# A change to a kernel

A Trainium2 kernel in raw Bass. Each change is traced through the code before it is run; then its result is given, and at the end why.

## The inputs

From the reference program:

~~~python
D_MODEL = 1024
BATCH = 1
SEQ = 512
DEPTH = 2
GRID_W = 64
Q_BLOCK = 128
ROPE_THETA = 10000.0
EPS = 1e-6
GQA_HEADS = 8
GQA_KV_HEADS = 2
GQA_GROUP = GQA_HEADS // GQA_KV_HEADS
GQA_HEAD_DIM = 64
GQA_WIDTH = GQA_HEADS * GQA_HEAD_DIM
GQA_KV_WIDTH = GQA_KV_HEADS * GQA_HEAD_DIM
MLA_HEADS = 8
MLA_Q_RANK = 256
MLA_KV_RANK = 128
MLA_NOPE_DIM = 64
MLA_ROPE_DIM = 32
MLA_V_DIM = 64
MLA_QK_DIM = MLA_NOPE_DIM + MLA_ROPE_DIM
MLA_WIDTH = MLA_HEADS * MLA_V_DIM
MIX_WIDTH = GQA_WIDTH + MLA_WIDTH
IN_SIZES = (GQA_WIDTH, GQA_KV_WIDTH, GQA_KV_WIDTH, MLA_Q_RANK, MLA_KV_RANK + MLA_ROPE_DIM)
IN_WIDTH = sum(IN_SIZES)
IN_OFFSETS = tuple(int(v) for v in np.cumsum(IN_SIZES)[:-1])
MEM_TOKENS = 256
MEM_HEADS = 4
MEM_HEAD_DIM = 128
MEM_WIDTH = MEM_HEADS * MEM_HEAD_DIM
N_EXPERTS = 16
EXPERT_FF = 512
EC_CAPACITY_FACTOR = 2
CHUNK = 64
D_MIX = D_MODEL
A_WIDTH = D_MIX // 4
A_HEADS = 4
A_HEAD_DIM = A_WIDTH // A_HEADS
A_BLOCK = 128
POOL_WINDOWS = (2, 4, 8, 16)
def setup_inputs(seed=0):
    out = dict(first_inputs(seed))
    for name, value in second_inputs(seed + 1).items():
        if name != "x":
            out[name + "_2"] = value
    return out
def setup_inputs(seed=0):
    import zlib
    import numpy as np
    out = dict(_drawn_inputs(seed))
    spreads = {}
    factors = {'ln_mem': 7.04, 'ln_mem_kv': 4.555, 'a_vnorm_g_2': 4.468, 'conv_b_2': 2.714}
    for name, (base, spread) in spreads.items():
        noise = np.random.default_rng([zlib.crc32(name.encode()), seed]).standard_normal(out[name].shape)
        drawn = base * np.exp(spread * noise) if base else spread * noise
        out[name] = __import__('jax').numpy.asarray(drawn.astype(out[name].dtype))
    for name, factor in factors.items():
        out[name] = (out[name] * factor).astype(out[name].dtype)
    return out
~~~

## The kernel

This version passes the check below. Parts that the changes do not touch are left out, as marked.

~~~python
from contextlib import ExitStack
import concourse.bass as bass
from concourse import mybir
F32 = mybir.dt.float32
F32R = mybir.dt.float32r
ALU = mybir.AluOpType
ACT = mybir.ActivationFunctionType
AX = mybir.AxisListType
EPS = 1e-6
KB = 1024
NT = 4
D = 1024
# ... lines 13 to 32 left out
    def mark(self, *keys):
        self.n += self.step
        for k in keys:
            self.val[k] = self.n
        return self.sem, self.step
    def point(self, *key):
        self.val[key] = self.n
    def at(self, *key):
        assert not self.strict or key in self.val, key
        return self.sem, self.val.get(key, 0)
    def free(self, b, n):
        return self.sem, self.val.get(("free", b, n), 0)
# ... lines 45 to 47 left out
    def wait_ge(self, sem, value):
        if self.seen.get(id(sem), 0) < value:
            self.eng.wait_ge(sem, value)
            self.seen[id(sem)] = value
# ... lines 52 to 57 left out
SEQ = dict(mix=(4, 0, 1, 2, 3, 5, 6, 7), mem=(0, 1, 2, 3))
# ... lines 59 to 64 left out
class Order:
# ... lines 66 to 75 left out
    def do(self, *step):
        self.steps.append(step)
    def take(self):
        b = min((b for b in self.banks if not b["held"]), key=lambda b: b["since"])
        b["held"] = True
        b["n"] += 1
        return b["i"], b["n"] - 1
    def drop(self, u):
        b = self.banks[u[0]]
        assert b["held"] and b["n"] - 1 == u[1]
        self.turn += 1
        b["held"], b["since"] = False, self.turn
# ... lines 88 to 94 left out
    def load(self, after=None):
# ... lines 96 to 140 left out
    def tm(self, src, K, ntile, out, before={}):
# ... lines 142 to 159 left out
    def om(self, src, K, h, out, before={}):
# ... lines 161 to 185 left out
    def scale(self, ns, between=lambda: None):
        if ns != 6:
            u = self.take()
            self.do("nstat", ns, u)
# ... lines 190 to 199 left out
    def head(self, ns, s, scaled=True):
# ... lines 201 to 211 left out
        self.scale(ns, third)
# ... lines 213 to 387 left out
    def memory(self, l):
# ... lines 389 to 398 left out
        self.scale(ns, lambda: key(2))
# ... lines 400 to 468 left out
        self.do("point", "mem_out", l)
        for j in range(34, 38):
            self.do("eload", l, j, ("mem_out",))
    def moe(self, l):
        self.do("point", "moe", l)
        n = 192
        self.eload, self.ecur = NS + 3, 0
        def used(i):
            if place(i) >= NS:
                return
            if self.eload < n:
                self.do("eload", l, self.eload, ("chunk", i))
                self.eload += 1
            elif 3 <= place(i) < 3 + NSTAGE:
                self.limit = NCH
                self.load(("echunk", l, i))
        i, u = self.fm(("moe", l), None)
        assert self.split == self.cur == self.limit
        self.do("point", "router", l)
        u2 = self.take()
        self.do("nstat", 3 * l + 2, u2)
        self.drop(u2)
        for j in (*range(16, 22), 13, *range(38, 41)):
            self.do("eload", l, j, ("router",))
        self.do("logits", l, u, i)
        self.drop(u)
        u = self.take()
        self.do("lg_turn", l, u)
        self.do("softmax0", l, u)
        self.drop(u)
        parts = [(m, half) for m in range(NT) for half in range(2)]
        def xtok(k):
            for m, half in parts[:k]:
                u = self.take()
                self.do("xtok", l, m, half, u)
                self.drop(u)
                if half:
                    self.do("xstore", l, m)
            del parts[:k]
        xtok(1)
        self.do("exp", l)
        xtok(3)
# ... lines 511 to 516 stand in the diff
        self.do("topk", l, u, u2)
        self.drop(u)
        self.drop(u2)
        u2 = self.take()
        self.do("count", l, u2)
        self.drop(u2)
        def choose(j):
            self.do("select", l, j)
            u = self.take()
            self.do("gate", l, j, u)
            self.drop(u)
            if j < 2:
                self.do("fetch", l, j)
        def turn_x(j):
            for h in range(2):
                u = self.take()
                self.do("xT", l, j, h, u)
                self.drop(u)
            if 0 < j < 7:
                self.do("fetch", l, j + 1)
# ... lines 537 to 542 stand in the diff
                    choose(4 * j + kc)
                for o, u in enumerate((G, U)):
                    a = self.ecur
                    self.ecur += 2
                    self.do("expert1", l, j, kc, o, u, a)
                    used(a)
                    used(a + 1)
            self.do("act", l, j, G, U)
            self.drop(G)
            self.drop(U)
        def tact(j):
            u = self.take()
            self.do("tact", l, j, u)
            self.drop(u)
        def down(j, ks=(0, 1, 2, 3), hs=(0, 1)):
            if 0 in ks and 0 in hs:
                self.Y = [self.take(), self.take()]
            for k in ks:
                a = self.ecur + 2 * k
                self.do("expert2", l, j, k, hs, self.Y, a)
                if 1 in hs:
                    used(a)
                    used(a + 1)
            if 3 in ks:
                for h in hs:
                    yout(j, h)
                if 1 in hs:
                    self.ecur += 8
        def yout(j, h):
            self.do("yout", l, j, h, self.Y[h])
            self.drop(self.Y[h])
        def scatter(j, between=None):
            for f in range(8):
                if f == 5 and between:
                    between()
                u = self.take()
                self.do("scatter", l, j, f, u)
                self.do("add", ("e", l, j), f, u, ("scatter", l, j, f))
                self.drop(u)
# ... lines 582 to 589 stand in the diff
            if j > 1:
                scatter(j - 2)
            if j:
                self.do("selT", l, j - 1)
            if 0 < j < 6:
                down(j - 1)
        down(5, (0, 1, 2))
        tact(6)
        down(5, (3,))
        down(6, (0, 1))
        scatter(5)
        self.do("selT", l, 6)
        down(6, (2, 3))
        gate_up(7)
        self.do("rope_load", l)
        scatter(6, lambda: tact(7))
        self.do("selT", l, 7)
        down(7, (0, 1))
        down(7, (2, 3), (0,))
        self.do_split()
        down(7, (2, 3), (1,))
        self.do_split()
        self.do("point", "experts", l)
        scatter(7)
    def mixer2(self, l):
        s = ("mix2", l)
        self.do("point", "mixer2", l)
        ns = 6 + 2 * l
        self.rb = [(2, ("n", ns))]
        self.do("m2_load", l)
        ready = self.head(ns, s)
        self.do("m2_zero", l)
        self.yf, self.yt, self.pairs = [False] * 8, [False] * 8, 0
        def parts():
            for n in range(8):
                if self.yf[n] and not self.yt[n] and self.pairs > n // 2 - (n > 5):
                    self.do("part", l, n)
                    self.yt[n] = True
        def first():
            if ready:
                return ready.pop(0)
            i, u = self.fm(s, None)
            self.do("rs", ns, i, u, 128)
# ... lines 633 to 822 left out
def f(ap):
    return ap.bitcast(F32)
class Layout:
    def __init__(self, nc, ps, dram):
        self.ps, self.dram = ps, dram
        n = [0]
        def at(name, off, shape, dt=F32):
            n[0] += 1
            return nc.alloc_sbuf_tensor_at(f"{name}_{n[0]}", shape, dt, offset=B0 + off)
        def A(name, off, shape, dt=F32):
            return at(name, OA + off, shape, dt)
        def T(name, off, shape, dt=F32):
            return at(name, OT + off, shape, dt)
# ... lines 836 to 854 left out
        self.idx = at("idx", oc + 544, [128, 8], mybir.dt.uint32)
        self.gperm = at("gperm", oc + 576, [128, 16])
        oc += 640
        assert B0 + oc <= 229344, oc
        self.nsq = [T("nsq0", 0, [128, 512]), T("nsq1", 2 * KB, [128, 512])]
        self.nrow = T("nrow", 8 * KB, [128, 512])
        self.nacc = T("nacc", 10 * KB, [128, 512])
        Rx, Rm = A("Rx", 52 * KB, [128, 512]), T("Rm", 4 * KB, [128, 512])
        Rs = at("Rs", OC + 1408 + 4 * KB, [128, 512])
        self.R = [Rx, Rm, Rm, Rx, Rm, Rm, Rs, Rs, Rs, Rs]
# ... lines 865 to 886 left out
        slot = [OA + 76 * KB, OA + 80 * KB, OA + 84 * KB, OA + 44 * KB, OA + 48 * KB]
        self.raw = [at(f"raw{i}", o, [128, 512]) for i, o in enumerate(slot)]
        self.sq = [at(f"sq{i}", o + 2 * KB, [128, 512]) for i, o in enumerate(slot)]
        self.oT = A("oT", 0, [128, 8, 512])
        self.ygh = A("ygh", 16 * KB, [128, 4, 512], F32R)
        self.ygl = A("ygl", 24 * KB, [128, 4, 512], F32R)
        self.tmp = [T(f"tmp{i}", 2 * KB * i, [128, 512]) for i in range(6)]
        self.y1h = A("y1h", 8 * KB, [128, 4, 512], F32R)
        self.y1l = A("y1l", 0, [128, 4, 512], F32R)
        self.mq = at("mq", OH, [128, 8, 512])
        self.mk = at("mk", OH + 16 * KB, [128, 8, 512])
        Pr = [A(f"Pr{i}", (32, 42)[i] * KB, [128, 512]) for i in range(2)] + self.tmp[2:4]
        PT = [A(f"PT{i}", (60, 68, 34, 52)[i] * KB, [128, 4, 512]) for i in range(4)]
        self.mx = A("mx", 32 * KB, [128, 2, D])
        self.mj = A("mj", 40 * KB, [128, 2, D])
        self.mTh = A("mTh", 48 * KB, [128, 8, 256], F32R)
        self.mTl = A("mTl", 56 * KB, [128, 8, 256], F32R)
        self.moh = A("moh", 0, [128, 4, 512], F32R)
        self.mol = A("mol", 8 * KB, [128, 4, 512], F32R)
        self.qT = A("qT", 16 * KB, [128, 4, 512])
        self.kT = A("kT", 24 * KB, [128, 4, 256])
        self.mV = A("V", 28 * KB, [128, 2, 512])
        mPr = [A(f"mP{i}", 32 * KB + 2 * KB * i, [128, 2, 256]) for i in range(2)]
        mPT = [A(f"mPT{i}", 36 * KB + 4 * KB * i, [128, 2, 512]) for i in range(3)]
        self.Pr, self.PT = {"mix": Pr, "mem": mPr}, {"mix": PT, "mem": mPT}
        self.xtk = at("xtk", OH, [128, NT, D])
        self.xin = at("xin", OH, [128, 8, 128])
        self.hact = at("hact", OH + 4 * KB, [128, 512])
        self.eT = at("hT", OH + 6 * KB, [128, 4, 128])
        self.xr = at("xr", OH + 8 * KB, [128, D])
        self.eT = [self.eT] * 6 + [at("hT6", OH + 8 * KB, [128, 4, 128]), self.eT]
        self.Yh = at("Yh", OH + 12 * KB, [128, 1024], F32R)
        self.row = at("row", OH + 28 * KB, [128, 8, 64])
        self.SelT = at("SelT", OH + 30 * KB, [128, 512], F32R)
        self.Sel = T("Sel", 4 * KB, [128, 4, 256], F32R)
        self.Yl = T("Yl", 4 * KB, [128, 1024], F32R)
        self.th = T("th", 8 * KB, [128, 512])
        early = [A(f"ws{i}", (64 + 4 * i) * KB, [128, 1024]) for i in range(6)]
        wa = [A(f"wa{i}", 4 * i * KB, [128, 1024]) for i in range(16)]
        wr = [at(f"wr{i}", OWH + 4 * KB * i, [128, 1024]) for i in range(6)]
        wt = [at(f"wt{i}", OH + (16 + 4 * i) * KB, [128, 1024]) for i in range(3)] + [T("wt3", 0, [128, 1024])]
        wh = [at(f"wh{i}", OH + o * KB, [128, 1024]) for i, o in enumerate((28, 12, 4))]
# ... lines 929 to 934 stand in the diff
        self.mask = T("mask", 5 * KB, [128, 4, 16])
        self.aff = T("aff", 10 * KB, [128, 4, 16])
        self.posT = T("posT", 10 * KB + 256, [128, 4, 16])
        self.lg = T("lg", 10 * KB + 512, [128, 4, 16])
        self.affr = T("affr", 10 * KB + 768, [128, 4, 8, 8], F32R)
        self.m8 = T("m8", 11 * KB + 768, [16, 8])
        self.lgT = T("lgT", 6 * KB, [16, 512])
        self.Ar = [[A(f"Ar{i}_{j}", 5 * KB * i + 2 * (0, 1024, 1792, 2304)[j], [128, 512 - 128 * j]) for j in range(4)]
                   for i in range(2)]
        self.ps2 = [A(f"ps2{i}", 10 * KB + 2112 * i, [128, 528]) for i in range(2)]
        self.u = A("u", 16 * KB, [128, 2, 512])
        self.v = A("v", 20 * KB, [128, 2, 512])
        self.vtok = A("vtok", 24 * KB, [128, 4, 256])
        self.q = A("q", 28 * KB, [128, 4, 512])
        self.k = A("k", 36 * KB, [128, 4, 512])
        self.g = A("g", 44 * KB, [128, 4, 512])
        self.V = A("V", 52 * KB, [128, 4, 512])
        self.dt = A("dt", 60 * KB, [128, 8, 512])
        self.sg = A("sg", 76 * KB, [128, 4, 128])
        self.bias = A("bias", 78 * KB, [128, 2, 128])
        self.bw = A("bw", 79 * KB, [128, 2, 128])
        self.icnt = A("icnt", 80 * KB, [128, 2, 512])
        self.B64 = A("B64", 84 * KB, [128, 128])
        self.ysb = A("ysb", 84 * KB + 512, [128, 512])
        self.xb = [T(f"xb{i}", 2112 * i, [128, 528]) for i in range(2)]
        self.t2 = [T(f"t2{i}", 4224 + 2 * KB * i, [128, 512]) for i in range(3)]
        self.rt = [A(f"rt{i}", (16 + 2 * i) * KB, [128, 512]) for i in range(2)]
        self.y2h = [A(f"y2h{i}", o * KB, [128, 512], F32R) for i, o in enumerate((28, 36, 30, 38, 32, 40, 24, 26))]
        self.y2l = [A(f"y2l{i}", o * KB, [128, 512], F32R) for i, o in enumerate((16, 18, 80, 82, 44, 46, 48, 50))]
        self.inh = A("inh", 0, [128, 22, 512], F32R)
        self.inl = A("inl", 44 * KB, [128, 22, 512], F32R)
        self.t3 = [T(f"t3{i}", 2 * KB * i, [128, 512]) for i in range(6)]
        self.fg = T("fg", 0, [128, D])
        h8 = acts_of(self.hTh, self.hTl, 8)
        self.acts = {}
        for l in range(2):
            for s in ("mix", "mem", "moe", "mix2", "ffn"):
                self.acts[s, l] = h8
            self.acts["y2", l] = [(h[:, :], lo[:, :]) for h, lo in zip(self.y2h, self.y2l)]
            self.acts["mo", l] = acts_of(self.moh, self.mol, 4)
            self.acts["memkv", l] = acts_of(self.mTh, self.mTl, 8)
            self.acts["y", l] = acts_of(self.ygh, self.ygl, 4) + acts_of(self.y1h, self.y1l, 4)
# ... lines 977 to 987 left out
    def expert(self, l, i):
# ... lines 989 to 996 left out
        if r < 16:
            kc, s, e = r // 4, r // 2 % 2, r % 2
            return (wg, wu)[s][l, 2 * j + e, kc * 256:(kc + 1) * 256, :].rearrange("(p k) n -> p (k n)", p=128)
# ... lines 1000 to 1005 left out
NHEAD = dict(mix=2, mem=1)
# ... lines 1007 to 1019 left out
def vec1(M, l, n, k=0):
    c = l * NV1 + V1[n][0] + k
    return M.vecs[:, c:c + 1]
def vec2(M, l, n, k=0):
# ... lines 1024 to 1030 left out
def pe_program(eng, S, M, steps):
    q, pe = Queue(eng), eng
    def claim(u):
        b, n = u
        if n:
            q.wait_ge(*S.act.free(b, n - 1))
            q.wait_ge(*S.dve.free(b, n - 1))
        return M.ps[b]
    def warm(o, n):
        for _ in range(n):
            pe.matmul(o[:, 0:128], M.ident, M.ident, start=True, stop=True)
# ... lines 1042 to 1050 left out
    for name, *a in steps:
# ... lines 1052 to 1094 left out
        elif name == "nstat":
# ... lines 1096 to 1105 left out
            t.then_inc(*S.pe.mark(("nstat", ns)))
# ... lines 1107 to 1127 left out
        elif name == "om":
# ... lines 1129 to 1134 left out
            for kk in range(2):
                r = slice(kk * 512 + 128 * j, kk * 512 + 128 * j + 128)
# ... lines 1137 to 1232 left out
        elif name == "scores":
# ... lines 1234 to 1237 left out
            terms, v, scale = M.pair(kind, l, p, h)
# ... lines 1239 to 1324 left out
            t.then_inc(*S.pe.mark(("aff_turn", l)))
        elif name == "topk":
            l, u, u2 = a
            o = claim(u2)
            for r in range(7):
                q.wait_ge(*S.dve.at("round", l, r))
                warm(o, 5)
            q.wait_ge(*S.dve.at("topk", l))
            for m in range(NT):
                t = pe.transpose(o[:, m * 16:(m + 1) * 16], M.work[:, m * 128:(m + 1) * 128], M.ident[0:16, 0:16])
            t.then_inc(*S.pe.mark(("work_turn", l)))
        elif name == "count":
            l, u = a
            o = claim(u)
            mask = M.mask[:, :, :].rearrange("p m e -> p (m e)")
            q.wait_ge(*S.dve.at("upto", l))
            q.wait_ge(*S.pool.at("ones", l))
            q.wait_ge(*S.dve.at("mask", l))
            pe.matmul(o[:, 0:64], M.upto[:, :], mask, start=True, stop=False, skip_group_check=True)
            for m in range(1, NT):
                t = pe.matmul(o[:, 16 * m:64], M.ones[:, :], mask[:, 0:64 - 16 * m], start=False, stop=m == NT - 1,
                              skip_group_check=True)
            t.then_inc(*S.pe.mark(("count", l)))
        elif name == "xtok":
            l, m, half, u = a
            o = claim(u)
            for i in range(4):
                q.wait_ge(*S.dve.at("x", 3 * l + 2, 4 * half + i))
                t = pe.transpose(o[:, i * 128:(i + 1) * 128], M.x[:, 4 * half + i, m * 128:(m + 1) * 128], M.ident)
            t.then_inc(*S.pe.mark(("xtok", l, m, half)))
        elif name == "xt":
            m, half, u = a
            o = claim(u)
            for i in range(4):
                q.wait_ge(*S.dve.at("x", 9, 4 * half + i))
                t = pe.transpose(o[:, i * 128:(i + 1) * 128], M.x[:, 4 * half + i, m * 128:(m + 1) * 128], M.ident)
            t.then_inc(*S.pe.mark(("xt", m, half)))
        elif name == "gate":
            l, j, u = a
            o = claim(u)
            q.wait_ge(*S.dve.at("affr", l))
            r = slice(j % 2 * 128, j % 2 * 128 + 128)
            for m in range(NT):
# ... lines 1368 to 1381 stand in the diff
        elif name == "expert1":
            l, j, kc, half, u, c = a
            if kc == 0:
                claim(u)
            w = []
# ... lines 1387 to 1393 stand in the diff
                    r = slice(64 * e, 64 * e + 64)
                    t = pe.matmul(M.ps[u[0]][r, :], M.xin[:, k, r], w[e][:, kk * 512:(kk + 1) * 512],
                                  start=k == 0, stop=k == 7)
            t.then_inc(*S.pe.mark(("e", l, c), ("e", l, c + 1), ("gu", l, j, half)))
        elif name == "tact":
            l, j, u = a
            o = claim(u)
            q.wait_ge(*S.dve.at("hact", l, j))
            for i in range(4):
                t = pe.transpose(o[:, i * 128:(i + 1) * 128], M.hact[:, i * 128:(i + 1) * 128], M.ident)
            t.then_inc(*S.pe.mark(("tact", l, j)))
        elif name == "expert2":
            l, j, k, hs, Y, c = a
            w = []
            for e in range(2):
                q.wait_ge(*S.slot[place(c + e)].at("e", l, c + e))
                w.append(M.slots[l][place(c + e)])
            q.wait_ge(*S.act.at("eT", l, j))
            for h in hs:
                if k == 0:
                    claim(Y[h])
                for e in range(2):
                    r = slice(64 * e, 64 * e + 64)
                    t = pe.matmul(M.ps[Y[h][0]][r, :], M.eT[j][:, k, r], w[e][:, h * 512:(h + 1) * 512],
                                  start=k == 0, stop=k == 3)
            t.then_inc(*S.pe.mark(("e", l, c), ("e", l, c + 1), ("down", l, j), *(("down", l, j, h) for h in hs)))
        elif name == "scatter":
            l, j, i, u = a
            o = claim(u)[:, :]
            q.wait_ge(*S.dve.at("selT", l, j))
            q.wait_ge(*S.act.at("Yh", l, j, i // 4))
            q.wait_ge(*S.dve.at("Yl", l, j, i // 4))
            c = slice(i * 128, i * 128 + 128)
            pe.matmul(o, M.Yh[:, c], M.SelT[:, :], start=True, stop=False)
            t = pe.matmul(o, M.Yl[:, c], M.SelT[:, :], start=False, stop=True)
            t.then_inc(*S.pe.mark(("scatter", l, j, i)))
        elif name == "g_stat":
            l, u = a
            o = claim(u)
            q.wait_ge(*S.act.at("g_sq", l))
            for m in range(NT):
                for j in range(2):
                    t = pe.matmul(o[:, m:m + 1], M.t2[j][:, m * 128:(m + 1) * 128], M.one, start=j == 0, stop=j == 1)
# ... lines 1437 to 1468 left out
        elif name == "intra":
            l, h, j, u = a
            p, r = h // 2, slice(64 * (h % 2), 64 * (h % 2) + 64)
# ... lines 1472 to 1502 left out
def act_program(eng, S, M, steps):
    q, ac = Queue(eng), eng
    def copy(o, i, *keys, f=ACT.Copy, **kw):
        return ac.activation(o, i, f, **kw).then_inc(*S.act.mark(*keys))
    for name, *a in steps:
# ... lines 1508 to 1515 left out
        elif name == "prep":
# ... lines 1517 to 1519 left out
            copy(M.acts[src][k][0], M.x[:, k, :], ("hi", src, k), scale=gain(M, *src, k))
# ... lines 1521 to 1535 left out
        elif name == "whi_half":
            l, i, h = a
            c = slice(512 * h, 512 * h + 512)
# ... lines 1539 to 1541 left out
        elif name == "feat":
# ... lines 1543 to 1547 left out
            for k, u in enumerate(us, k0):
                q.wait_ge(*S.pe.at("feat", s, l, k))
                copy(M.acts[s, l][k][0][:, 0:N], M.ps[u[0]][:, 0:N], ("hi", (s, l), k), scale=gain(M, s, l, k))
        elif name == "close":
# ... lines 1552 to 1554 left out
            ac.activation(b[:, :], M.xt[:, m, h * 512:(h + 1) * 512], ACT.Square, scale=1.0 / 32.0,
# ... lines 1556 to 1581 left out
        elif name == "heads":
# ... lines 1583 to 1585 left out
            for g in range(2):
                r, o = slice(64 * g, 64 * g + 64), slice(64 - 64 * g, 128 - 64 * g)
# ... lines 1588 to 1614 left out
        elif name == "scores":
            kind, l, n, u = a
            i, r = divmod(n, NHEAD[kind] * NT)
            scale = M.pair(kind, l, SEQ[kind][i], r // NT)[2]
# ... lines 1619 to 1625 left out
            copy(M.Pr[kind][n % 4][:, :], M.ps[u[0]][:, 0:nk], ("exp", kind, l, n), ("free",) + u, f=ACT.Exp,
                 bias=M.st[:, c + 1:c + 2], scale=scale, accum_out=M.st[:, c + 2:c + 3])
# ... lines 1628 to 1641 left out
        elif name == "mscores":
# ... lines 1643 to 1647 left out
            for i in range(2):
                copy(M.Pr["mem"][d % 2][:, i, :], M.ps[u[0]][:, i * 256:(i + 1) * 256], ("mexp", l, d), ("free",) + u,
                     f=ACT.Exp, bias=M.st[:, c + 2 + i:c + 3 + i], scale=128 ** -0.5,
# ... lines 1651 to 1680 left out
            l, g, j, u = a
            q.wait_ge(*S.dve.at("y", l, g, j))
            q.wait_ge(*S.pe.at("point", "latent", l))
            q.wait_ge(*S.pe.at("values", "mix", l, 4 * g + 3))
            copy((M.y1h if g else M.ygh)[:, j, :], M.tmp[j % 2][:, :], ("hi", ("y", l), 4 * g + j))
        elif name == "mem_rows":
            l, = a
            for m in range(2):
                q.wait_ge(*S.mem_in[m].at("mem", l))
                ac.activation(M.mj[:, m, :], M.mx[:, m, :], ACT.Square, scale=1.0 / 32.0,
                              accum_out=M.st[:, 12 + m:13 + m]).then_inc(*S.act.mark(("mj", l, m)))
        elif name == "mem_k":
            l, j, u, i = a
            q.wait_ge(*S.pe.at("fm", i))
            all_before(q, S, "memory", l)
            copy(M.kT[:, j, :], M.ps[u[0]][:, 0:256], ("mem_k", l, j), ("free",) + u)
        elif name == "mem_v":
            l, m, u, i = a
            q.wait_ge(*S.pe.at("tm", i, m))
            copy(M.mV[:, m, :], M.ps[u[0]][:, :], ("mem_v", l, m), ("free",) + u)
        elif name == "mem_q":
            l, j, u, i = a
            q.wait_ge(*S.dve.at("rs", i))
            copy(M.qT[:, j, :], M.ps[u[0]][:, :], ("mem_q", l, j), ("free",) + u)
        elif name == "logits":
            l, u, i = a
            q.wait_ge(*S.pe.at("fm", i))
            copy(M.lgT[:, :], M.ps[u[0]][0:16, :], ("lgT", l), ("free",) + u)
        elif name == "exp":
            l, = a
            q.wait_ge(*S.dve.at("lg", l))
            copy(M.lg[:, :, :], M.lg[:, :, :], ("exp", l), f=ACT.Exp)
        elif name == "xtok":
            l, m, half, u = a
            q.wait_ge(*S.pe.at("xtok", l, m, half))
            q.wait_ge(*S.pe.at("point", "router", l))
            all_before(q, S, "moe", l)
            o = M.xtk[:, m, half * 512:half * 512 + 512].rearrange("p (c k r) -> p c k r", c=2, k=2)
            x = M.ps[u[0]][:, :].rearrange("p (c r k) -> p c k r", c=2, k=2)
            copy(o, x, ("xtok", l, m, half), ("free",) + u)
        elif name == "xstore":
            l, m = a
# ... lines 1723 to 1735 stand in the diff
        elif name == "act":
            l, j, G, U = a
            q.wait_ge(*S.pe.at("gu", l, j, 0))
            if j:
                q.wait_ge(*S.dve.at("hact", l, j - 1))
            q.wait_ge(*S.dve.at("gate", l, j))
            copy(M.th[:, :], M.ps[G[0]][:, :], ("th", l, j), f=ACT.Tanh, scale=M.st[:, 168 + j:169 + j])
        elif name == "tact":
            l, j, u = a
            q.wait_ge(*S.pe.at("tact", l, j))
            if j == 6:
                q.wait_ge(*S.pe.at("xT", l, 7, 1))
            elif j:
                q.wait_ge(*S.pe.at("down", l, j - 1))
            copy(M.eT[j][:, :, :], M.ps[u[0]][:, :].rearrange("p (a s) -> p a s", a=4), ("eT", l, j), ("free",) + u)
        elif name == "yout":
            l, j, h, u = a
            q.wait_ge(*S.pe.at("down", l, j, h))
            q.wait_ge(*S.dve.at("gate", l, j))
            if j:
                q.wait_ge(*S.pe.at("scatter", l, j - 1, 7))
            copy(M.Yh[:, h * 512:(h + 1) * 512], M.ps[u[0]][:, :], ("Yh", l, j, h),
                 scale=M.st[:, 160 + j:161 + j])
        elif name == "gelu_v":
            l, j, u, i = a
            q.wait_ge(*S.dve.at("rs", i))
            all_before(q, S, "mixer2", l)
            copy(M.v[:, j, :], M.ps[u[0]][:, :], ("gelu_v", l, j), ("free",) + u, f=ACT.Gelu_apprx_tanh)
        elif name == "xb":
            l, j, u, i = a
            q.wait_ge(*S.dve.at("rs", i))
            copy(M.xb[j][:, 16:528], M.ps[u[0]][:, :], ("xb", l, j), ("free",) + u)
        elif name == "g_sq":
            l, = a
            for j in range(2):
                q.wait_ge(*S.act.at("gelu_v", l, j))
                copy(M.t2[j][:, :], M.v[:, j, :], ("g_sq", l), f=ACT.Square)
        elif name == "blend":
            l, j, u = a
            q.wait_ge(*S.pe.at("blend", l, j))
            copy(M.xb[j][:, 16:528], M.ps[u[0]][:, :], ("blend", l, j), ("free",) + u, scale=vec2(M, l, "b_scale", j))
        elif name == "V2":
# ... lines 1778 to 1780 left out
            copy(M.V[:, m, :], M.ps[u[0]][:, :], ("V2", l, m), ("free",) + u, scale=M.st[:, c:c + 1])
# ... lines 1782 to 1815 left out
        elif name == "silu_g":
            l, j, u, i = a
            q.wait_ge(*S.dve.at("rs", i))
            copy(M.g[:, j, :], M.ps[u[0]][:, :], ("tanh_g", l, j), f=ACT.Tanh, scale=0.5)
# ... lines 1820 to 1825 left out
        elif name == "conv":
# ... lines 1827 to 1834 left out
            copy(M.t3[s + c][:, :], M.ps[u[0]][:, :], ("conv", l, j, c), f=ACT.Identity, bias=vec2(M, l, "conv_b", t),
                 scale=vec2(M, l, "conv_w", 88 + t))
        elif name == "taps":
            l, j, c, u = a
            if c == 0:
                s = 3 * (j % 2)
                q.wait_ge(*S.dve.at("conv", l, j, 0))
                copy(M.t3[s + 2][:, :], M.t3[s][:, :], ("tanh_f", l, j), f=ACT.Tanh, scale=0.5)
# ... lines 1843 to 1846 left out
def pool_program(eng, S, M, steps):
# ... lines 1848 to 1854 left out
    def row_scale(ns, m):
# ... lines 1856 to 1860 left out
        power(o, 1, ("scale", ns, m))
    q.wait_ge(*S.c0.at("c0"))
    q.wait_ge(*S.vec.at("vec"))
    for name, *a in steps:
# ... lines 1865 to 1878 left out
        elif name == "nstat":
            ns, u = a
            q.wait_ge(*S.dve.at("nstat", ns))
# ... lines 1882 to 1885 left out
                power(M.st[:, c:c + 4], 4, ("npow6", part))
        elif name == "stat":
            l, tile, u = a
            q.wait_ge(*S.dve.at("stat", l, tile))
            col, n = COL[tile]
            power(M.st[:, col:col + NT * n], NT * n, ("pow", l, tile))
        elif name == "oscale":
            l, g, u = a
            q.wait_ge(*S.dve.at("oscale", l, g))
            power(M.st[:, 16 + 4 * g:20 + 4 * g], 4, ("pow", l, "o%d" % g))
        elif name == "head_rot":
            l, tile, u = a
            q.wait_ge(*S.dve.at("head_norm", l, tile))
            q.wait_ge(*S.pe.at("rot", l, tile))
            q.wait_ge(*S.rope.at("rope", l))
            after_own()
            r = M.raw[SLOT[tile]][:, :]
            gp.tensor_tensor(r, r, M.cosg[:, :], ALU.mult).then_inc(*S.pool.mark(("head_cos", l, tile)))
        elif name == "y":
            l, g, j, u = a
            if g == 0:
                q.wait_ge(*S.act.at("hi", ("y", l), j))
                after_own()
                gp.tensor_tensor(M.ygl[:, j, :], M.tmp[j % 2][:, :], f(M.ygh[:, j, :]), ALU.subtract).then_inc(
                    *S.pool.mark(("lo", ("y", l), j)))
        elif name == "mem_rows":
            l, = a
            for m in range(2):
                c = M.st[:, 12 + m:13 + m]
                q.wait_ge(*S.act.at("mj", l, m))
                after_own()
                gp.tensor_scalar(c, c, EPS, None, ALU.add).then_inc(*S.pool.mark())
                power(c, 1, ("mem_scale", l, m))
        elif name == "softmax0":
            l, u = a
            all_before(q, S, "moe", l)
            after_own()
            gp.memset(M.ones[:, :], 1.0).then_inc(*S.pool.mark(("ones", l)))
        elif name == "fetch":
            l, j = a
            q.wait_ge(*S.dve.at("idx", l, j))
            for m in range(NT):
# ... lines 1928 to 1933 stand in the diff
        elif name == "m2_zero":
            l, = a
            q.wait_ge(*S.pe.at("nturn", 6 + 2 * l, int(l == 0)))
            for t in M.xb + M.ps2:
                after_own()
                gp.memset(t[:, 0:16], 0.0).then_inc(*S.pool.mark(("edges", l)))
            for s in S.sgu:
                q.wait_ge(*s.at("sgu", l))
            after_own()
            gp.memset(M.sg[64:128, :, 0:64], 0.0).then_inc(*S.pool.mark(("sg_zero", l)))
        elif name == "g_stat":
            l, u = a
            q.wait_ge(*S.dve.at("g_stat", l))
            power(M.st[:, 16:20], 4, ("g_pow", l))
        elif name == "r_stat":
            l, p, u = a
            q.wait_ge(*S.dve.at("r_stat", l, p))
            power(M.st[:, 32:40], 8, ("pow", l, "r%d" % p))
def sp_program(eng, S, M, steps):
    q, sp = Queue(eng), eng
    for name, *a in steps:
        if name == "start":
            for m in range(NT):
                sp.dma_start(M.xn[:, m, :], M.dram["x"][m * 128:(m + 1) * 128, :]).then_inc(*S.x_in[m].mark(("x_in",)))
        elif name == "load":
            i, after = a
            if i >= NSTAGE:
                q.wait_ge(*S.whi.at("w", i - NSTAGE))
                q.wait_ge(*S.wlo.at("w", i - NSTAGE))
            if after:
                q.wait_ge(*S.pe.at("e", *after[1:]))
            sp.dma_start(M.stage[i % NSTAGE][:, :], M.dram["wpk"][i]).then_inc(*S.stage[i % NSTAGE].mark(("load", i)))
        elif name == "start2":
            for i, t in enumerate((M.cosg, M.sing, M.mcs)):
                sp.dma_start(t[:, :], M.dram["rope1"][i]).then_inc(*S.rope.mark(("rope", 0)))
            sp.dma_start(M.lng[:, :], M.dram["fing"][0, 0:1, :].rearrange("a (k p) -> p (a k)", p=128),
                         allow_slow_non_contiguous=True).then_inc(
                *S.fing.mark(("fing", 0)))
        elif name == "mem_load":
            l, = a
            all_before(q, S, "attended", l)
            for m in range(2):
                sp.dma_start(M.mx[:, m, :], M.dram["mem"][m * 128:(m + 1) * 128, :]).then_inc(
                    *S.mem_in[m].mark(("mem", l)))
            if l == 0:
                for i in range(2):
                    c = i * NV1 + V1["ln_ffn"][0]
                    for half in range(2):
                        for k in range(2):
                            r, col = slice(64 * half, 64 * half + 64), 8 * i + k
                            sp.dma_start(M.gperm[r, col:col + 7:2], M.dram["vecs"][k::2, c + half:c + half + 7:2],
                                         allow_slow_non_contiguous=True).then_inc(*S.gperm.mark(("gperm",)))
        elif name == "mk_rope":
            l, = a
            q.wait_ge(*S.act.at("krope", l))
            q.wait_ge(*S.dve.at("krope", l))
            q.wait_ge(*S.pe.at("point", "hdone", l))
            for p in range(4):
                sp.dma_start(M.mk[64:128, 2 * p:2 * p + 2, :],
                             M.krope[64:128, :].unsqueeze(1).to_broadcast([64, 2, 512])).then_inc(*S.mk[p].mark(("mk", l)))
        elif name == "early":
            l, = a
            all_before(q, S, "memory", l)
            for i in (0, 1, 2, 9, 10, 11, 12):
                sp.dma_start(M.slots[l][i][:, :], M.expert(l, i)).then_inc(*S.slot[i].mark(("e", l, i)))
        elif name == "eload":
            l, i, after = a
# ... lines 2001 to 2009 stand in the diff
                q.wait_ge(*S.whi.at("w", after[1]))
                q.wait_ge(*S.wlo.at("w", after[1]))
            elif after[0] == "chunk":
                q.wait_ge(*S.pe.at("e", l, after[1]))
            elif after[0] == "router":
                q.wait_ge(*S.pe.at("point", "router", l))
            s = place(i)
            sp.dma_start(M.slots[l][s][:, :], M.expert(l, i)).then_inc(*S.slot[s].mark(("e", l, i)))
        elif name == "rope_load":
            l, = a
            q.wait_ge(*S.pe.at("e", l, 171))
            for i, t in enumerate((M.cosg, M.sing)):
                sp.dma_start(t[:, :], M.dram[("rope1", "rope2")[l]][i]).then_inc(*S.rope.mark(("rope", l + 1)))
        elif name == "m2_load":
            l, = a
            all_before(q, S, "mixer2", l)
            s = M.dram["sgu"]
            sp.dma_start(M.sg[:, :, :], s[l, :, 0:512].rearrange("p (h t) -> p h t", h=4)).then_inc(
                *S.sgu[0].mark(("sgu", l)))
            sp.dma_start(M.bias[:, :, :], s[l, :, 512:768].rearrange("p (h t) -> p h t", h=2)).then_inc(
                *S.sgu[1].mark(("sgu", l)))
            sp.dma_start(M.bw[:, :, :], s[l, :, 768:1024].rearrange("p (h t) -> p h t", h=2)).then_inc(
                *S.sgu[2].mark(("sgu", l)))
            sp.dma_start(M.icnt[:, :, :], M.dram["pool"][:, 0:1024].rearrange("p (h t) -> p h t", h=2)).then_inc(
                *S.pool_in[0].mark(("pool", l)))
            sp.dma_start(M.B64[:, :], M.dram["pool"][:, 1024:1152]).then_inc(*S.pool_in[1].mark(("pool", l)))
            sp.dma_start(M.dt[:, :, :], M.dram["dtab"]).then_inc(*S.dtab.mark(("dtab", l)))
        elif name == "fg_load":
            q.wait_ge(*S.act.at("hi", ("inner", 1), 21))
            q.wait_ge(*S.dve.at("lo", ("inner", 1), 21))
            sp.dma_start(M.fg[:, :], M.dram["fing"][1]).then_inc(*S.fing.mark(("fing", 1)))
        elif name == "final":
            m, = a
            q.wait_ge(*S.dve.at("final", m))
            sp.dma_start(M.dram["out"][m * 128:(m + 1) * 128, :], M.xn[:, m, :]).then_inc(*S.out[m].mark(("out",)))
        elif name == "end":
            for m in range(NT):
                q.wait_ge(*S.out[m].at("out"))
def dve_program(eng, S, M, steps):
    q, ve = Queue(eng), eng
    def tt(o, a, b, op, *keys):
        ve.tensor_tensor(o, a, b, op).then_inc(*S.dve.mark(*keys))
# ... lines 2052 to 2079 left out
    for name, *a in steps:
# ... lines 2081 to 2099 left out
        elif name == "nstat":
            ns, u = a
            q.wait_ge(*S.pe.at("nstat", ns))
            ts(M.st[:, 0:4], M.ps[u[0]][:, 0:4], 1.0 / 1024, ALU.mult, ("nstat", ns), ("free",) + u, s2=EPS, op1=ALU.add)
# ... lines 2104 to 2143 left out
        elif name == "wlo_half":
            l, i, h = a
            c = slice(512 * h, 512 * h + 512)
# ... lines 2147 to 2244 left out
        elif name == "heads":
            l, tile = a
            raw = M.raw[SLOT[tile]]
            for g in range(2):
                r, o = slice(64 * g, 64 * g + 64), slice(64 - 64 * g, 128 - 64 * g)
# ... lines 2250 to 2266 left out
        elif name == "scores":
            kind, l, n, u = a
            c = 64 + 4 * (n % 8)
            scale = M.pair(kind, l, SEQ[kind][n // (NHEAD[kind] * NT)], 0)[2]
# ... lines 2271 to 2280 left out
            ts(M.st[:, c + 1:c + 2], M.st[:, c:c + 1], -scale, ALU.mult, ("ng", kind, l, n))
# ... lines 2282 to 2361 left out
        elif name == "topk":
            l, u, u2 = a
            q.wait_ge(*S.pe.at("aff_turn", l))
            q.wait_ge(*S.pe.at("nstat", 3 * l + 2))
# ... lines 2366 to 2386 left out
        elif name == "count":
            l, u = a
            q.wait_ge(*S.pe.at("count", l))
            tt(M.posT[:, :, :], M.ps[u[0]][:, 0:64].rearrange("p (m e) -> p m e", m=4), M.mask[:, :, :], ALU.mult,
               ("posT", l), ("free",) + u)
        elif name == "select":
# ... lines 2393 to 2396 left out
            for m in range(NT):
                pb = M.posT[:, m, 2 * j:2 * j + 2].unsqueeze(2).to_broadcast([128, 2, 64])
                r = slice(j % 2 * 128, j % 2 * 128 + 128)
                tt(M.Sel[:, m, r].rearrange("p (e s) -> p e s", e=2), pb,
                   M.iota.unsqueeze(1).to_broadcast([128, 2, 64]), ALU.is_equal, ("select", l, j, m))
        elif name == "gate":
# ... lines 2403 to 2405 left out
            ve.tensor_copy(M.idx[:, j:j + 1], o[:, 6:7]).then_inc(*S.dve.mark(("idx", l, j)))
            ve.tensor_copy(M.st[:, 184 + j:185 + j], o[:, 6:7]).then_inc(*S.dve.mark())
            for e in range(2):
                r = slice(64 * e, 64 * e + 64)
                ve.tensor_reduce(M.st[r, 160 + j:161 + j], o[r, 2 * e:2 * e + 2], AX.X, ALU.add).then_inc(*S.dve.mark())
            h = M.st[:, 168 + j:169 + j]
            ve.tensor_reduce(h, o[:, 4:6], AX.X, ALU.add).then_inc(*S.dve.mark(("free",) + u))
# ... lines 2413 to 2439 left out
        elif name == "yout":
# ... lines 2441 to 2445 left out
            o = slice(h * 512, (h + 1) * 512)
# ... lines 2447 to 2465 left out
        elif name == "means":
            l, j = a
            X, w, c = M.xb[j], M.ps2[0], M.ps2[1]
            W = slice(16, 528)
# ... lines 2470 to 2577 left out
        elif name == "final":
            m, = a
            q.wait_ge(*S.pool.at("scale", 10, m))
# ... lines 2581 to 2583 left out
def build(nc, x_in, mem_in, wpk, wg, wu, wd, vecs_in, c0_in, rope1_in, rope2_in, dtab_in, pool_in, sgu_in,
          fing_in, out):
    with ExitStack() as ctx:
# ... lines 2587 to 2591 left out
        S = Semaphores(signal)
        ps = [ctx.enter_context(nc.psum_tensor(f"ps{i}", [128, 512], F32)) for i in range(8)]
        M = Layout(nc, ps, dict(x=x_in, mem=mem_in, wpk=wpk, wg=wg, wu=wu, wd=wd, vecs=vecs_in, c0=c0_in, rope1=rope1_in,
                                rope2=rope2_in, dtab=dtab_in, pool=pool_in, sgu=sgu_in, fing=fing_in, out=out,
                                xrow=[nc.dram_tensor(f"xrow{l}", (512, D), F32, kind="Internal").ap() for l in range(2)]))
# ... lines 2597 to 2618 left out
class Semaphores:
    def __init__(self, signal):
# ... lines 2621 to 2627 left out
        self.xrow = [signal(f"rows_out{m}", 16) for m in range(NT)]
        self.xr = signal("rows_in", 16)
        self.gperm = signal("gains_in", 16)
# ... lines 2631 to 2635 left out
def _consts(np):
    c0 = np.zeros((128, NC0), np.float32)
    c0[:, C_ID:C_ID + 128] = np.eye(128)
    R = np.zeros((128, 128), np.float32)
# ... lines 2640 to 2643 left out
    c0[:, C_RT:C_RT + 128] = R.T
# ... lines 2645 to 2656 left out
    a = axial(64).T
    rope1[0] = np.tile(np.cos(a), (4, 1))
    rope1[1] = np.tile(np.sin(a), (4, 1))
    a = axial(32).T
# ... lines 2661 to 2664 left out
    a = (t.astype(np.float32)[:, None] * inv).astype(np.float32).T
# ... lines 2666 to 2679 left out
def kernel(**inputs):
# ... lines 2681 to 2684 left out
    I = {k: np.asarray(v) for k, v in inputs.items()}
# ... lines 2686 to 2722 left out
    def vec(a):
        vs.append(a.reshape(-1, 128).T)
# ... lines 2725 to 2761 left out
~~~

## The check

Each version is built for the chip and then run in the instruction-level simulator with its race detector on. The run must end, and the outputs must be finite and agree with the reference within bounds. A version can fail by a data race, a semaphore race, a deadlock, NaN or inf, wrong values, a read of memory that it has not written, or a refusal by the build. The simulator fills memory that was never written with NaN and refuses most reads of bytes that still belong to an earlier tile.

## Change 1, to the kernel above

~~~diff
--- before.py
+++ after.py
@@ -511,6 +511,7 @@
         u = self.take()
         self.do("softmax1", l, u)
         xtok(len(parts))
+        self.do("xg", l)
         for j in range(14, 16):
             self.do("eload", l, j, ("stored",))
         u2 = self.take()
@@ -537,6 +538,8 @@
         def gate_up(j):
             G, U = self.take(), self.take()
             for kc in range(4):
+                if kc == 1 and j == 0:
+                    turn_x(0)
                 if kc == 3 and 0 < j < 7:
                     tact(j - 1)
                 if 0 < 4 * j + kc < 8:
@@ -582,8 +585,10 @@
                 if j == 7:
                     self.prep(3 * l + 3, f)
         choose(0)
+        u = self.take()
+        self.do("gx", l, u)
+        self.drop(u)
         self.do("eload", l, 41, ("fetched",))
-        turn_x(0)
         for j in range(7):
             gate_up(j)
             turn_x(j + 1)
@@ -929,6 +934,8 @@
         ws = at("ws6", OC + 1408, [128, 1024])
         self.slots = [early[0:3] + [self.stage[(38 * (l + 1) + i) % NSTAGE] for i in range(NSTAGE)] + early[3:] + [ws] +
                       wr + wa[12:] + wa[4:12] + wa[0:4] + wt + wh for l in range(2)]
+        xg = [T("xg0", 0, [128, 2, 256]), T("xg1", 8 * KB, [128, 2, 256])]
+        self.xg = [xg[m // 2][:, m % 2, :] for m in range(NT)]
         self.work = T("work", 2 * KB, [16, 512])
         self.upto = T("upto", 4 * KB, [128, 128])
         self.ones = T("ones", 4 * KB + 512, [128, 128])
@@ -1368,14 +1375,21 @@
                 q.wait_ge(*S.dve.at("select", l, j, m))
                 t = pe.matmul(o[:, 0:8], M.Sel[:, m, r], M.affr[:, m, j, :], start=m == 0, stop=m == NT - 1)
             t.then_inc(*S.pe.mark(("gate", l, j)))
+        elif name == "gx":
+            l, u = a
+            o = claim(u)
+            for k in range(2):
+                c = slice(k * 128, k * 128 + 128)
+                for m in range(NT):
+                    q.wait_ge(*S.act.at("xg", l, m))
+                    q.wait_ge(*S.dve.at("select", l, 0, m))
+                    t = pe.matmul(o[:, c], M.xg[m][:, c], f(M.Sel[:, m, 0:128]), start=m == 0, stop=m == NT - 1)
+                t.then_inc(*S.pe.mark(("gx", l, k)))
         elif name == "xT":
             l, j, h, u = a
             o = claim(u)
-            if j == 0 and h == 0:
-                q.wait_ge(*S.dve.at("idx", l, 0))
-                warm(o, 16)
             q.wait_ge(*S.xr.at("xr", l, j))
-            for i in range(4):
+            for i in range(2 if j == 0 and h == 0 else 0, 4):
                 c = (4 * h + i) * 128
                 t = pe.transpose(o[:, i * 128:(i + 1) * 128], M.xr[:, c:c + 128], M.ident)
             t.then_inc(*S.pe.mark(("xT", l, j, h)))
@@ -1387,7 +1401,10 @@
             for e in range(2):
                 q.wait_ge(*S.slot[place(c + e)].at("e", l, c + e))
                 w.append(M.slots[l][place(c + e)])
-            q.wait_ge(*S.act.at("xin", l, j, kc // 2))
+            if j == 0 and kc == 0:
+                q.wait_ge(*S.act.at("gx", l))
+            else:
+                q.wait_ge(*S.act.at("xin", l, j, kc // 2))
             for kk in range(2):
                 k = 2 * kc + kk
                 for e in range(2):
@@ -1723,13 +1740,27 @@
             for h in range(2):
                 q.wait_ge(*S.act.at("xtok", l, m, h))
             ac.dma_start(M.dram["xrow"][l][m * 128:(m + 1) * 128, :], M.xtk[:, m, :]).then_inc(*S.xrow[m].mark(("xrow", l)))
+        elif name == "xg":
+            l, = a
+            q.wait_ge(*S.pe.at("nstat", 3 * l + 2))
+            for m in range(NT):
+                q.wait_ge(*S.act.at("xtok", l, m, 0))
+                copy(M.xg[m], M.xtk[:, m, 0:256], ("xg", l, m))
+        elif name == "gx":
+            l, u = a
+            q.wait_ge(*S.xrow[0].at("xrow", l))
+            q.wait_ge(*S.gperm.at("gperm"))
+            for k in range(2):
+                q.wait_ge(*S.pe.at("gx", l, 1))
+                copy(M.xin[:, k, :], M.ps[u[0]][:, k * 128:(k + 1) * 128], *((("gx", l), ("free",) + u) if k else ()),
+                     scale=M.gperm[:, 8 * l + k:8 * l + k + 1])
         elif name == "xT":
             l, j, h, u = a
             q.wait_ge(*S.pe.at("xT", l, j, h))
             if j:
                 q.wait_ge(*S.pe.at("gu", l, j - 1, 1))
             q.wait_ge(*S.gperm.at("gperm"))
-            for i in range(4):
+            for i in range(2 if j == 0 and h == 0 else 0, 4):
                 k = 4 * h + i
                 copy(M.xin[:, k, :], M.ps[u[0]][:, i * 128:(i + 1) * 128],
                      *((("xin", l, j, h), ("free",) + u) if i == 3 else ()), scale=M.gperm[:, 8 * l + k:8 * l + k + 1])
@@ -1928,6 +1959,7 @@
                 q.wait_ge(*S.xrow[m].at("xrow", l))
             if j:
                 q.wait_ge(*S.pe.at("xT", l, j - 1, 1))
+            q.wait_ge(*S.act.at("xg", l, NT - 1))
             gp.indirect_dma_start(M.xr[:, :], None, M.dram["xrow"][l][:, :],
                                   bass.IndirectOffsetOnAxis(M.idx[:, j:j + 1], 0)).then_inc(
                 *S.xr.mark(("xr", l, j)))
@@ -2001,9 +2033,10 @@
             if after[0] in ("mem_kv", "mem_done", "mem_out"):
                 q.wait_ge(*S.pe.at("point", after[0], l))
             elif after[0] == "fetched":
-                q.wait_ge(*S.pe.at("count", l))
+                q.wait_ge(*S.pe.at("gx", l, 1))
                 q.wait_ge(*S.xr.at("xr", l, 0))
             elif after[0] == "stored":
+                q.wait_ge(*S.act.at("xg", l, NT - 1))
                 for m in range(NT):
                     q.wait_ge(*S.xrow[m].at("xrow", l))
             elif after[0] == "split":
~~~

### Trace

1. The diff, hunk by hunk.
 - `moe`: new step `xg` after the last `xtok`.
 - `gate_up`: `turn_x(0)` moves to `kc == 1` of trip 0.
 - After `choose(0)`: a new step `gx` takes one PSUM bank and drops it; the old `turn_x(0)` goes.
 - Layout: `xg0` at T+0 and `xg1` at T+8 KB, [128, 2, 256] fp32, 2 KiB per partition each.
 - PE: new `gx`; `xT` (0,0) loses its `idx` wait, its warm-up and its first two transposes; `expert1` trip (0,0) waits on ACT `gx`.
 - ACT: new `xg` and `gx`; `xT` (0,0) copies only i = 2, 3.
 - Pool: `fetch` gains a wait on `xg`.
 - SP: `fetched` waits PE `gx` 1 in place of `count`; `stored` also waits `xg`.

2. Who else owns T+0..2 KB and T+8..10 KB? Printed tenants are `nsq0`, `tmp0` and `wt3` (T+0..4 KB) for the first, and `nrow`, `tmp4` and `th` for the second. `work` is T+2..4 KB, `Sel` T+4..8 KB, `lgT` T+6..8 KB, `aff`/`posT`/`lg`/`affr` from T+10 KB. So the new tiles meet neither the top-k scratch nor `Sel`.

3. Are the norm tenants finished when ACT writes? `xg` waits `S.pe.at("nstat", 3 * l + 2)`, the matmul that ends this norm's statistic; DVE `topk` waits on the same mark before its scratch work over `nsq1`/`nacc` space. The `nstat` lines that read the norm scratch are left out, so whether `nrow` has a later reader in `moe` cannot be seen. No printed `moe` step names it.

4. Which load lands in `wt3`? `early` loads 0, 1, 2, 9..12, so NSTAGE is 6 and the list positions are early 0-2, stage 3-8, early 9-11, `ws` 12, `wr` 13-18, `wa` 19-34, `wt` 35-38, `wh` 39-41. `self.eload = NS + 3` with first free chunk 42 gives NS = 39, the `wh` positions being single-use. Read literally, chunk 38 at `router` would be `wt3`, over `work`; that disagrees with a passing kernel.

5. Correction to step 4: `place` is left out and need not be the identity. With chunks 13, 14, 15 in positions 39-41 and 16..41 in 13..38, everything agrees: 34-37 are `wa0..3` after `mem_out`, 38-40 are `wt0..2` after `router`, 14 and 15 are `wh` at OH+12 KB and OH+4 KB over `xtk` after `stored`, and 41 is `wt3` after `fetched`. Hence chunk 41 overwrites `xg0`.
 Its wait is now `S.pe.at("gx", l, 1)`, after the last read of `xg0`. `gx` comes after `count` on PE, and the Trainium skill's TensorE page says matmuls start and end in program order, so the old `count` protection of `work` is kept.

6. Can `th` overwrite `xg1` early? ACT `act` 0 waits `S.pe.at("gu", l, 0, 0)`, marked by an `expert1` after `gx` on PE. Closed.

7. `xg` reads `M.xtk[:, m, 0:256]`. Are those columns written? `xtok` half 0 writes columns 0..511, and the copy waits `S.act.at("xtok", l, m, 0)`, an explicit same-engine wait. Who overwrites `xtk` later?
 - `xr` (OH+8..12 KB, token block 2): `fetch` waits `xg` NT-1 and all four `xrow`.
 - Chunks 14 and 15: `stored` waits the same set.
 - `xin` (OH..4 KB, block 0): ACT `gx` waits `xrow[0]` for the store, and PE `gx` 1, which itself waited every `xg`. Its copies touch OH..1 KB.
 ACT is strict FIFO, so the mark for m = 3 covers m = 0..2.

8. The matmul: `M.xg[m][:, c]` is [128 tokens, 128 features], `f(M.Sel[:, m, 0:128])` is [128 tokens, 128 slots], both fp32 and in SBUF; the output is features by slots, the orientation `xT` gives. k = 0 takes columns 0..127 and k = 1 takes 128..255, as `xT` i = 0, 1 did. m = 0 starts, m = 3 stops; then k = 1 starts in the same bank. By the PSUM page that start clears bits over the bank, not data, and group k = 0 is finished by then, so its values stay. ACT waits `gx` 1 for both copies, so it never reads the bank while PE writes it.

9. Does `Sel` hold the same gather as `idx`? The `gate` matmul contracts the same `Sel` slice with `affr` to make the index, so slot 64e+s names the same token on both paths. The gain is `M.gperm[:, 8 * l + k ...]`, the same column as in `xT`, and `gperm` is waited. Values match.

10. `select` 2 rewrites `Sel[:, m, 0:128]`. Its waits are left out; a wait on PE `gate` 0 alone would leave `gx` uncovered, since `gx` follows `gate` 0. Is there another order? `choose(1)` runs at kc = 1 and `choose(2)` at kc = 2. DVE `gate` 1 copies out of the bank PE `gate` 1 fills, and comes before `select` 2 on the DVE queue; PE `gate` 1 is issued after `gx`, and matmuls complete in order. DVE `gate` 1 must wait on that product to read it, though its wait line is among those left out. On that data dependence `select` 2 follows `gx`. `select` 1 uses 128:256.

11. Trips of `gate_up(0)`. kc = 0 reads `xin` k = 0, 1 and waits ACT `gx`, marked on the k = 1 copy. kc = 1: `turn_x(0)` first, `xT` (0,0) fills columns 256..511 and ACT copies k = 2, 3, marking `xin` 0,0 at i = 3; `expert1` waits `kc // 2` = 0. kc = 2 and 3 read k = 4..7 and wait h = 1. The last trip, j = 7, keeps its full transposes, since the skip needs j == 0 and h == 0. The unwritten half of the (0,0) bank is never read. Writes to k = 2, 3 cannot disturb the kc = 0 reads of k = 0, 1.

12. Banks: `G` and `U` are held while `turn_x(0)` and `choose(1)` take one bank at a time, out of eight. `gx` marks `("free",) + u` on its final copy, and `claim` waits for the preceding user. No accumulation shares a bank with another, and `expert1` into `G` or `U` resumes in its own bank.

13. Deadlock? `fetch` 0 needs `idx` 0, `xrow` and `xg`, all earlier steps. `fetch` 1 needs `xT` 0,1, still issued before `choose(1)`. Chunk 41 needs `gx` and `xr` 0, both earlier. Chunks 14 and 15 need only `xtok` and `xg`, and are first used at kc = 3. ACT `gx` waits a store ACT has already issued. No wait points forward.

14. The removed `idx` wait on PE guarded only warm-up matmuls that read `ident`. The `xr` read is still held by `S.xr.at("xr", l, j)`, and Pool `fetch` waits `idx` itself.

15. Weighing: no printed line leaves an access open. The riskiest new one is the read of `Sel` by `gx` against `select` 2, closed by PE order through `gate` 1; next is the reuse of T+0 and T+8 KB, closed by the `nstat`, `gx` 1 and `gu` waits. The doubt left is a hidden user of `nrow`. The forecast is that the run ends with right values.

Verdict before the run: it passes the check (chance of passing: 86 in 100).

### Result

The version passed the check. It also gave the right result on a Trainium2 chip.

## Why change 1 passed

A near version failed with a data race:

~~~text
RaceCondition: Single-core race (core 0)
WRITE(xr_105_153) without proper synchronization with prior op READ(xtk_101_149) which is Activation instruction #360, but this WRITE is only synchronized with Activation instructions through #356. The current op is SDMA packets on SWDGE queue 0 (qPoolDynamic) engines 0,1,2,3,4,5,6,7,8,9,10,11,12,13,14,15 (#0 on engine 0).
Prior Instruction I-12781 : ACT Activation out=[dt.float32@xg1_150_198_set:[[512, 128], [1, 256]]] in=[dt.float32@xtk_101_149_set+2048:[[4096, 128], [1, 256]], 0, 1, 0] func=ActivationFunctionType.Copy  update:S[act_done]++1
[cut]
~~~

From that version to this one:

~~~diff
--- before.py
+++ after.py
@@ -1960,4 +1960,5 @@
             if j:
                 q.wait_ge(*S.pe.at("xT", l, j - 1, 1))
+            q.wait_ge(*S.act.at("xg", l, NT - 1))
             gp.indirect_dma_start(M.xr[:, :], None, M.dram["xrow"][l][:, :],
                                   bass.IndirectOffsetOnAxis(M.idx[:, j:j + 1], 0)).then_inc(
~~~

The easiest break was `xr` landing on `xtk` before the new ACT copies had read it. `xr` sits at OH+8 KB and is 4 KiB per partition; `xtk` starts at OH with 4 KiB per token block, so `xr` is exactly block m = 2. `xg` adds `copy(M.xg[m], M.xtk[:, m, 0:256], ("xg", l, m))`, a second reader of that block.

The old waits `q.wait_ge(*S.xrow[m].at("xrow", l))` show that the stores have finished. The stores are issued before `self.do("xg", l)`, so they say nothing of the later copies.

The near version lacks only `q.wait_ge(*S.act.at("xg", l, NT - 1))` in `fetch`. Its message names the pair: the write of `xr` by the queue `qPoolDynamic`, against the read by I-12781 of `xtk` at +2048, which is 2 × 1024 elements, block 2, with output `xg1`. That read is Activation instruction #360; the write was ordered only through #356.

With the line, Pool issues the gather only after the m = 3 copy, and ACT's strict FIFO puts the m = 2 copy before it. The deciding rule comes from the code and the message: a wait on a store does not cover a different reader that follows it. The near version on a chip: not run.

The trace in hindsight. The forecast was right. Step 7 decided it: "`xr` (OH+8..12 KB, token block 2): `fetch` waits `xg` NT-1 and all four `xrow`." Step 15 ranked `Sel` as riskiest, where the near run broke at `xr`.

Step 2 is false in "Printed tenants are `nsq0`, `tmp0` and `wt3`": `xb0`, `t3` 0 and `fg` also start at T+0, and `t3` 4 (T+8 KB), `t2` 1 (T+6272..8320 bytes) and `t2` 2 (T+8320 bytes) meet `xg1`. Step 12 is false in "No accumulation shares a bank with another": `expert1` keeps the groups of two experts open in one bank, on partitions 0-63 and 64-127, which are different quadrants, and the two groups of `gx` share a bank one after the other. Step 13 is false in "need only `xtok` and `xg`": `stored` also waits all four `xrow`.

Steps 3 and 10 rested on left-out lines, and step 5 on a guess at `place`. The pass shows no race on `nrow`, `Sel` or chunk 41 in this run, without confirming the guessed mapping.

To carry over. When a change adds a reader of a buffer whose bytes a later DMA reuses, check that the DMA's waits cover that reader too (by its own mark or, as here, a later compute mark of its engine), since waits on earlier readers such as stores do not cover it.
